# A change to a kernel

A Trainium2 kernel in raw Bass. Each change is traced through the code before it is run; then its result is given, and at the end why.

## The inputs

From the reference program:

~~~python
D_MODEL = 2048
BATCH = 1
SEQ = 512
DEPTH = 2
DEC_BATCH = 8
DEC_SEQ = 4
PAST_LEN = 2048
PAGE_SIZE = 128
N_A_LAYERS = DEPTH // 2
N_B_LAYERS = DEPTH - N_A_LAYERS
CONV_WIDTH = 3
CONV_DIM = D_MODEL
N_HEADS = 8
HEAD_DIM = D_MODEL // (2 * N_HEADS)
V_DIM = 2 * HEAD_DIM
QK_DIM = N_HEADS * 2 * HEAD_DIM
ATTN_DIM = N_HEADS * V_DIM
ROT_DIM = HEAD_DIM // 4
ROPE_THETA = 500000.0
Q_BLOCK = 128
EPS = 1e-6
LAMBDA_INITS = tuple(0.8 - 0.6 * math.exp(-0.3 * (N_A_LAYERS + j)) for j in range(N_B_LAYERS))
kernel_name = 'yoco_shortconv_diffattn_step'
_drawn_inputs = setup_inputs
def setup_inputs(seed: int = 0) -> dict:
    key = jax.random.key(seed)
    ks = jax.random.split(key, 20)
    f32 = jnp.float32
    n_pages = PAST_LEN // PAGE_SIZE
    n_used = DEC_BATCH * n_pages
    n_phys = n_used + max(1, n_used // 4)
    def nrm(k, shape, scale):
        return jax.random.normal(k, shape, f32) * scale
    def gain(k, shape):
        return 1.0 + 0.02 * jax.random.normal(k, shape, f32)
    page_table = jax.random.permutation(ks[0], n_phys)[:n_used].reshape(DEC_BATCH, n_pages).astype(jnp.int32)
    return {
        'x_prompt': nrm(ks[1], (BATCH, SEQ, D_MODEL), 1.0),
        'x_sample': nrm(ks[2], (DEC_BATCH, DEC_SEQ, D_MODEL), 1.0),
        'state_conv': nrm(ks[3], (N_A_LAYERS, DEC_BATCH, CONV_WIDTH - 1, CONV_DIM), 1.0),
        'cache_k': nrm(ks[4], (n_phys, PAGE_SIZE, N_HEADS, 2, HEAD_DIM), 1.0),
        'cache_v': nrm(ks[5], (n_phys, PAGE_SIZE, N_HEADS, V_DIM), 1.0),
        'page_table': page_table,
        'norm_a': gain(ks[6], (N_A_LAYERS, D_MODEL)),
        'w_in_a': nrm(ks[7], (N_A_LAYERS, D_MODEL, 4 * CONV_DIM), D_MODEL ** -0.5),
        'conv_w': nrm(ks[8], (N_A_LAYERS, CONV_WIDTH, CONV_DIM), CONV_WIDTH ** -0.5),
        'w_out_a': nrm(ks[9], (N_A_LAYERS, CONV_DIM, D_MODEL), CONV_DIM ** -0.5),
        'norm_kv': gain(ks[10], (D_MODEL,)),
        'w_kv': nrm(ks[11], (D_MODEL, QK_DIM + ATTN_DIM), D_MODEL ** -0.5),
        'k_norm': gain(ks[12], (HEAD_DIM,)),
        'norm_b': gain(ks[13], (N_B_LAYERS, D_MODEL)),
        'w_in_b': nrm(ks[14], (N_B_LAYERS, D_MODEL, QK_DIM + ATTN_DIM), D_MODEL ** -0.5),
        'q_norm': gain(ks[15], (N_B_LAYERS, HEAD_DIM)),
        'lam': nrm(ks[16], (N_B_LAYERS, 4, HEAD_DIM), 0.1),
        'subln_w': gain(ks[17], (N_B_LAYERS, V_DIM)),
        'w_out_b': nrm(ks[18], (N_B_LAYERS, ATTN_DIM, D_MODEL), ATTN_DIM ** -0.5),
    }
def setup_inputs(seed=0):
    import zlib
    import numpy as np
    out = dict(_drawn_inputs(seed))
    spreads = {}
    factors = {'norm_kv': 2.833, 'k_norm': 3.044, 'norm_b': 5.992, 'q_norm': 8.0, 'subln_w': 8.0}
    for name, (base, spread) in spreads.items():
        noise = np.random.default_rng([zlib.crc32(name.encode()), seed]).standard_normal(out[name].shape)
        drawn = base * np.exp(spread * noise) if base else spread * noise
        out[name] = __import__('jax').numpy.asarray(drawn.astype(out[name].dtype))
    for name, factor in factors.items():
        out[name] = (out[name] * factor).astype(out[name].dtype)
    return out
~~~

## The kernel

This version passes the check below. Parts that the changes do not touch are left out, as marked.

~~~python
import math
from contextlib import ExitStack
import concourse.bass as bass
from concourse import mybir
F32 = mybir.dt.float32
F32R = mybir.dt.float32r
I32 = mybir.dt.int32
ALU = mybir.AluOpType
ACT = mybir.ActivationFunctionType
AX = mybir.AxisListType
ds = bass.ds
P = 128
D = 2048
KT = D // P
SEQ = 512
NSEQ, NEW = 8, 4
CONV = 3
H = 8
HC = 2 * H
HD = 128
VD = 256
PAGE = 128
NPG = 16
PAST = NPG * PAGE
G = 2
GP = SEQ // G
GS = NSEQ * NEW // G
GT = GP + GS
T = G * GT
TT = SEQ // P
ROT = HD // 4
# ... lines 32 to 41 left out
class Chain:
    def __init__(self, eng, sem, base=0):
        self.eng, self.sem, self.base, self.n = eng, sem, base, 0
    def link(self, ins):
        ins.then_inc(self.sem, 1)
        self.n += 1
        self.eng.wait_ge(self.sem, self.base + self.n)
# ... lines 49 to 69 left out
def rsqrt(act, step, at, total, n, m, out, out_squared=None):
    act.activation(out, total, ACT.Ln, bias=m.EPSC[0:total.shape[0], 0:1], scale=1.0 / n).then_inc(step, 1)
    act.wait_ge(step, at + 1)
    if out_squared is not None:
        act.activation(out_squared, out, ACT.Exp, scale=-1.0).then_inc(step, 1)
    return act.activation(out, out, ACT.Exp, scale=-0.5).then_inc(step, 1)
# ... lines 76 to 84 left out
    m.ONES = sb("ones", [P, P])
# ... lines 86 to 88 left out
    m.GSUB = sb("subln_gain", [P, 2])
    m.PS = ctx.enter_context(nc.psum_tensor("psum", [P, 8, 512], F32))
    return m
def read_inputs(nc, m, d, st):
    with ExitStack() as ctx:
        def sb(name, shape, dt=F32):
            return ctx.enter_context(nc.sbuf_tensor(name, shape, dt))
        def sem(name):
            return new_sem(nc, m, name)
# ... lines 98 to 114 left out
        def _(sp):
# ... lines 116 to 128 left out
            for at, src, n in rows:
                sp.dma_start(prow[at:at + n, :], src).then_inc(par_in, 16)
        @block.gpsimd
        def _(pool):
            pool.memset(m.ONES[:, :], 1.0).then_inc(pool_step, 1)
# ... lines 134 to 158 left out
        def _(dve):
# ... lines 160 to 168 left out
            dve.tensor_tensor(lprod[:, :], m.PAR[:, LAM:LAM + 4:2], m.PAR[:, LAM + 1:LAM + 4:2],
                              ALU.mult).then_inc(lam_ready, 1)
            dve.tensor_scalar(m.GSUB[:, :], m.PAR[:, SUB:SUB + 2], 1.0 - LAM_INIT, None, ALU.mult).then_inc(dve_step, 1)
            dve.wait_ge(state_t, 1)
            dve.tensor_copy(st.STATE[:, :], m.PS[:, 5, 0:KT * GS]).then_inc(dve_step, 1)
# ... lines 174 to 177 left out
        def _(pe):
# ... lines 179 to 197 left out
            pe.matmul(m.PS[:, 4, 256:258], m.ONES[:, :], lprod[:, :], start=True, stop=True).then_inc(lam_sum, 1)
# ... lines 199 to 202 left out
def conv_in(nc, m, d, st):
    cols = [D, 2 * D, 3 * D, 0]
    NB = 4 * KT
    with ExitStack() as ctx:
        def sb(name, shape, dt=F32):
            return ctx.enter_context(nc.sbuf_tensor(name, shape, dt))
        def sem(name):
            return new_sem(nc, m, name)
# ... lines 211 to 234 left out
        def _(pool):
            with pool.Fori(0, KT) as j:
                for p in range(4):
                    pool.wait_ge(raw_in[p % 2], j * 32 + 16 * (p // 2 + 1))
                    pool.tensor_tensor(tiles(raw[p % 2][:, :]), tiles(raw[p % 2][:, :]),
                                       m.PAR[:, GA:GA + KT].unsqueeze(2).to_broadcast([P, KT, P]),
                                       ALU.mult).then_inc(scaled, 1)
        @block.scalar
        def _(act):
# ... lines 244 to 247 left out
            def body(j, last=False):
# ... lines 249 to 263 left out
                act.activation(st.YH[:, ds(j * T, T)], zs[:, :], ACT.Copy).then_inc(yh_ready, 1)
# ... lines 265 to 271 left out
        def _(dve):
# ... lines 273 to 283 left out
            def body(j, last=False):
# ... lines 285 to 287 left out
                dve.tensor_tensor(grouped(cg[:, :]), psum[0][:, :, 0:GT], grouped(st.RS2[:, :]), ALU.mult).then_inc(evacuated, 1)
# ... lines 289 to 294 left out
                for g in range(G):
                    ins = dve.tensor_tensor(us[:, 4 * g:4 * g + 4, 2:6],
# ... lines 297 to 322 left out
                dve.tensor_tensor(grouped(zs[:, :]), psum[0][:, :, 0:GT], grouped(m.RS[:, :]), ALU.mult).then_inc(evacuated, 1)
# ... lines 324 to 333 left out
                dve.tensor_tensor(grouped(zs[:, :]), psum[1][:, :, 0:GT], grouped(cg[:, :]), ALU.mult).then_inc(evacuated, 1)
# ... lines 335 to 356 left out
def conv_out(nc, m, d, st):
    with ExitStack() as ctx:
        def sb(name, shape, dt=F32):
            return ctx.enter_context(nc.sbuf_tensor(name, shape, dt))
        def sem(name):
            return new_sem(nc, m, name)
# ... lines 363 to 391 left out
        def _(act):
# ... lines 393 to 396 left out
            def body(j, last=False):
                for s in range(2):
# ... lines 399 to 401 left out
                    act.activation(m.XH[:, ds((j + s) * T, T)], x1[s][:, :], ACT.Copy).then_inc(xh_ready, 1)
# ... lines 403 to 464 left out
def project_heads(nc, m, d, st, kind):
# ... lines 466 to 470 left out
    with ExitStack() as ctx:
        def sb(name, shape, dt=F32):
            return ctx.enter_context(nc.sbuf_tensor(f"{kind}_{name}", shape, dt))
        def sem(name):
            return new_sem(nc, m, f"{kind}_{name}")
        raw = [sb(f"raw{s}", [P, D]) for s in range(2)]
        plain = [sb(f"plain{s}", [P, T]) for s in range(2)]
# ... lines 478 to 506 left out
        def _(pool):
            with pool.Fori(0, N // 2) as pair:
                for s in range(2):
                    pool.wait_ge(raw_in[s], pair * 16 + 16)
                    pool.tensor_tensor(tiles(raw[s][:, :]), tiles(raw[s][:, :]),
                                       m.PAR[:, gain:gain + KT].unsqueeze(2).to_broadcast([P, KT, P]),
                                       ALU.mult).then_inc(scaled, 1)
        @block.scalar
        def _(act):
# ... lines 516 to 528 left out
            def store_rows(n, s, slot_uses):
                if turn:
# ... lines 531 to 533 left out
                    act.activation(srows[s][:, :], m.PS[0:GS, 7, 0:G * P], ACT.Copy).then_inc(rows_ready, 1)
                    act.wait_ge(rows_ready, n * 2 + 3)
                    act.dma_start(out_p[:, :, ds(n * P, P)], rows[s][:, :].rearrange("p (t c) -> p t c", t=TT)).then_inc(rows_out[s], 16)
                    act.dma_start(out_s[:, :, ds(n * P, P)], srows[s][:, :].rearrange("p (g c) -> p g c", g=G)).then_inc(rows_out[s], 16)
# ... lines 538 to 542 left out
            def square(n, s):
                if norm:
                    act.wait_ge(evacuated, n + 3)
                    act.activation(sq[:, :], plain[s][:, :], ACT.Square).then_inc(sq_ready, 1)
                if silu:
                    act.wait_ge(evacuated, n + 3)
                    act.activation(r[s][:, :], plain[s][:, :], ACT.Exp, scale=-1.0).then_inc(ln_step, 2)
            def body(n, s):
# ... lines 551 to 554 left out
                if not isinstance(n, int) or n >= 2:
                    store_tile(n - 2, s)
                    half = (pair_of(n, s) - 1)
# ... lines 558 to 585 left out
        def _(dve):
# ... lines 587 to 591 left out
            def finish(n, s, uses):
                chain = Chain(dve, dve_step, n * (3 if silu else per))
                t, t32 = tile[s], tile[s][0:ROT, :]
                dve.wait_ge(ln_step, n * 2 + 2)
                dve.wait_ge(scratch_out[s], uses * 16 + 16)
                if turn:
                    dve.wait_ge(turned, n + 1)
# ... lines 599 to 605 stand in the diff
                chain.link(dve.scalar_tensor_tensor(out=t[:, :], in0=plain[s][:, :], scalar=m.PAR[:, ngain:ngain + 1],
                                                    in1=r[s][:, :], op0=ALU.mult, op1=ALU.mult))
                half = ROT // 2
                dve.sem_inc(granted, 1)
                chain.link(dve.stream_shuffle(swap[:, :], t32, [(i + half) % ROT for i in range(ROT)]))
                chain.link(dve.tensor_tensor(swap[:, :], swap[:, :], sin[:, :], ALU.mult))
                chain.link(dve.tensor_tensor(t32, t32, cos[:, :], ALU.mult))
                chain.link(dve.tensor_tensor(t32, t32, swap[:, :], ALU.add))
                dve.tensor_copy(keep[:, ds(n * G * GS, G * GS)].rearrange("p (g t) -> p g t", g=G),
                                grouped(t[:, :])[:, :, GP:GT]).then_inc(tile_ready, 1)
                assert chain.n == per
            def body(n, s, uses):
                if not (isinstance(n, int) and n == N - 1):
                    split_lo(n + 1, 1 - s)
                dve.wait_ge(block_done, n + 3)
                if norm or silu:
                    dve.tensor_tensor(grouped(plain[s][:, :]), psum[s][:, :, 0:GT], grouped(m.RS[:, :]), ALU.mult).then_inc(evacuated, 1)
                    if not isinstance(n, int) or n >= 1:
                        finish(n - 1, 1 - s, uses if s else uses - 1)
                else:
                    dve.wait_ge(turned, n + 1)
                    dve.tensor_tensor(grouped(tile[s][:, :]), psum[s][:, :, 0:GT], grouped(m.RS[:, :]), ALU.mult).then_inc(evacuated, 1)
# ... lines 628 to 682 left out
def attention(nc, m, d, st):
    NV = NPG + 1
# ... lines 685 to 687 left out
    NR = st.NR
    last_in = {t % NR: it for t, it in enumerate(items)}
    HQ = HC * NEW
    WQ = H * NEW
    B = 32
    NB = P // B
    NCH = D // B
    GRP = 2
    NG = NPG // GRP
    WHOLE = [1, 5, 9, 13]
    DVE_LO = [3, 7, 11, 15]
    POOL_LO = [p for p in range(NV) if p not in DVE_LO + WHOLE]
    NPARTS = 3
    PART = {p: n % NPARTS for n, p in enumerate(sorted(DVE_LO + POOL_LO))}
    with ExitStack() as ctx:
        def sb(name, shape, dt=F32):
            return ctx.enter_context(nc.sbuf_tensor(name, shape, dt))
        def sem(name):
            return new_sem(nc, m, name)
        ring = [sb(f"ring{s}", [P, D]) for s in range(NR)]
        kth = [sb(f"keys_turned{f}", [P, GRP * D // 2]) for f in range(2)]
# ... lines 709 to 711 left out
        sct = [sb(f"scores_turned{n}", [P, 2 * GRP * NB * B]) for n in range(2)]
# ... lines 713 to 723 left out
        pages = sb("page_ids", [1, NSEQ * NPG], I32)
        qh, kh, vh = sb("q_head", [P, 2 * SEQ]), sb("k_head", [P, 2 * SEQ]), sb("v_head", [P, TT * VD])
        zh = sb("z_head", [P, 2 * SEQ])
        pp = sb("prompt_probs", [P, 2 * SEQ])
        pmx, pden, pinv = sb("prompt_max", [P, 2]), sb("prompt_denom", [P, 2]), sb("prompt_inv", [P, 2])
        pwt = sb("prompt_weights_t", [P, TT * SEQ])
        o = sb("o_head", [P, 2 * SEQ])
        ro = sb("o_rms", [P, SEQ])
        orow = sb("o_rows", [WQ, D])
        ost = sb("o_sample", [P, HC * G * GS])
        page_in = [sem(f"page_in{s}") for s in range(NR)]
        ids_in, granted = sem("ids_in"), sem("b_granted")
        const_ready, const_step = sem("const2_ready"), sem("const2_step")
        cur_ready, qblk_ready = sem("cur_ready"), sem("qblk_ready")
        kt_ready, half_scored, sct_ready, moved = sem("kt_ready"), sem("half_scored"), sem("sct_ready"), sem("moved")
        moved_last = sem("moved_last")
        new_scored, max_ready, max_turned, diag_ready, max_spread = (sem("new_scored"), sem("max_ready"), sem("max_turned"),
# ... lines 741 to 744 left out
        v_hi, v_lo_pool, v_lo_dve, v_used = sem("v_hi"), sem("v_lo_pool"), sem("v_lo_dve"), sem("v_used")
        olo_ready, orow_ready, o_turned, out_taken = sem("olo_ready"), sem("orow_ready"), sem("o_turned"), sem("out_taken")
        head_in = [sem(f"head_in{n}") for n in range(4)]
        prompt_scored, prompt_maxed, prompt_exp, prompt_w = (sem("prompt_scored"), sem("prompt_maxed"), sem("prompt_exp"),
# ... lines 749 to 754 stand in the diff
        block = ctx.enter_context(nc.Block())
        KEYS = [0, 1]
        SMALL = 1
        PWT = 0
        OUT = m.PS[:, 2:6, :]
        PSC = 6
        NEWS = 0
        def in_slot(some, t):
            return len([u for u in some if u % NR == t % NR and u <= t])
        def arrived(eng, r, t):
# ... lines 765 to 777 stand in the diff
                arrived(eng, r, t)
        def split_done(eng, r, p):
            if p in WHOLE:
                eng.wait_ge(v_used, r * NV + (NV + p + 1))
            for by, sem_ in ((POOL_LO, v_lo_pool), (DVE_LO, v_lo_dve)):
                if p in by:
                    eng.wait_ge(sem_, r * len(by) + (len(by) + by.index(p) + 1))
        def page_turned(eng, i, p):
            eng.wait_ge(kt_ready, i * (2 * NPG) + (p // GRP * 2 * GRP + GRP + p % GRP + 1))
        def rows_of(p):
            return slice(0, P if p < NPG else NEW)
        def take_lo(eng, r, p, signal):
            eng.wait_ge(v_hi, r * len(PART) + (sorted(PART).index(p) + 1))
            rows = rows_of(p)
            eng.tensor_tensor(v_lo_of[PART[p]][rows, :], ring[(NPG + p) % NR][rows, :], v_hi_of[PART[p]][rows, :].bitcast(F32),
                              ALU.subtract).then_inc(signal, 1)
        def chunks(tile):
            return tile[:, :].rearrange("p (g c j) -> p g c j", g=GRP, c=NCH // 2)
        def move_scores(i, quad, blocks, put):
            for b in blocks:
                for a in range(4):
                    src = sct[quad % 2][a * B:(a + 1) * B, :].rearrange("p (g n s r) -> p n g s r", g=2, n=4, s=GRP)
                    dst = pr[b * B:(b + 1) * B, quad * 4 * HQ:(quad + 1) * 4 * HQ].rearrange(
# ... lines 801 to 805 left out
        def _(sp):
# ... lines 807 to 810 left out
            def load(what, seq, p, s):
                if p < NPG:
                    page = sp.value_load(pages[0:1, ds(seq * NPG + p, 1)], min_val=0, max_val=n_phys - 1)
                    src = (cache_k if what == "k" else cache_v)[ds(page, 1), :, :].rearrange("o p n -> (o p) n")
                    dst = ring[s][:, :]
                else:
                    src = new_v[ds(seq, 1), :, :].rearrange("o t n -> (o t) n")
                    dst = ring[s][0:NEW, :]
                sp.sem_inc(granted, 1)
                sp.dma_start(dst, src).then_inc(page_in[s], 16)
# ... lines 821 to 826 left out
            with sp.Fori(0, NSEQ - 1) as r:
                for t, (what, p) in enumerate(items):
# ... lines 829 to 831 left out
                    if t < NR:
                        split_done(sp, r - 1, last_in[s][1])
                    elif items[t - NR][0] == "k":
                        page_turned(sp, r + 1, items[t - NR][1])
                    else:
                        split_done(sp, r, items[t - NR][1])
                    load(what, r + 1 if what == "k" else r, p, s)
            for t, (_, p) in enumerate(items):
                if t >= NPG:
                    if t - NR >= NPG:
                        split_done(sp, NSEQ - 1, p - NR)
                    else:
                        split_done(sp, NSEQ - 2, last_in[t % NR][1])
                    load("v", NSEQ - 1, p, t % NR)
        @block.gpsimd
        def _(pool):
            def take_cur(i):
# ... lines 849 to 855 stand in the diff
            take_cur(0)
            pool.wait_ge(const_step, 3)
            pool.affine_select(out=mask_new[:, :], in_=mask_new[:, :], compare_op=ALU.is_ge, fill=BIG, base=0,
# ... lines 859 to 883 stand in the diff
                act.activation(wst[:, :].rearrange("p (g w) -> p g w", g=NPG)[:, :, 0:WQ],
                               wt[:, :].rearrange("p (g w) -> p g w", g=NPG), ACT.Copy).then_inc(whi_ready, 1)
            def move(i, quad, blocks=range(NB)):
                act.wait_ge(sct_ready, i * NG + (2 * quad + 2))
                move_scores(i, quad, blocks, lambda out, in_: act.activation(out, in_, ACT.Copy)).then_inc(moved, 1)
# ... lines 889 to 892 left out
            def value_hi(r, p):
# ... lines 894 to 901 left out
                act.activation(v_hi_of[PART[p]][rows, :], ring[(NPG + p) % NR][rows, :], ACT.Copy).then_inc(v_hi, 1)
            def prompt_exps(r, qb):
                n = (qb + 1) * P
                act.wait_ge(prompt_maxed, r * TT + (qb + 1))
# ... lines 906 to 908 left out
            def prompt_weights(r, qb):
                act.wait_ge(prompt_turned, r * TT + (qb + 1))
                act.activation(pwt[:, :].rearrange("p (b t) -> p b t", b=TT)[:, 0:qb + 1, qb * P:(qb + 1) * P],
                               m.PS[:, PWT, 0:(qb + 1) * P].rearrange("p (b t) -> p b t", t=P), ACT.Copy).then_inc(prompt_wt, 1)
            def with_values(r, nxt):
                def hi(*these):
                    for p in these:
                        value_hi(r, p)
                hi(0, 2, 3)
                if nxt:
                    move(r + 1, 3, (0, 1))
                prompt_exps(r, 0)
                hi(4, 6, 7)
                prompt_weights(r, 0)
                prompt_exps(r, 1)
                hi(8, 10)
                prompt_weights(r, 1)
                prompt_exps(r, 2)
                hi(11, 12)
                if nxt:
                    softmax_exp(r + 1)
                prompt_weights(r, 2)
                prompt_exps(r, 3)
                hi(14, 15)
                prompt_weights(r, 3)
# ... lines 934 to 965 stand in the diff
                dve.wait_ge(half_scored, i * (2 * NG) + (2 * g + 4))
                if g >= 4 and g % 2 == 0:
                    dve.wait_ge(moved, i * 4 + (g // 2 - 1))
                w = 4 * GRP * B
                dve.transpose(sct[(g // 2) % 2][:, (g % 2) * w:(g % 2 + 1) * w], m.PS[:, KEYS[g % 2], 0:w]).then_inc(sct_ready, 1)
            def weights_lo(r):
                dve.tensor_copy(wtf[:, :].rearrange("p (g w) -> p g w", w=WQ),
                                wt[:, :].rearrange("p (g w) -> p g w", w=WQ)[:, WHOLE[0]:NPG:4, :])
                dve.wait_ge(whi_ready, r + 1)
                ws = wst[:, :].rearrange("p (g w) -> p g w", g=NPG)
# ... lines 976 to 982 stand in the diff
                        ins = dve.tensor_copy(
# ... lines 984 to 1000 stand in the diff
            def soft_new(i, chain):
                dve.wait_ge(new_scored, i + 1)
                dve.tensor_tensor(prn[:, :].rearrange("p (m q) -> p m q", q=NEW),
                                  m.PS[0:NEW, NEWS, 0:HQ].rearrange("p (m q) -> p m q", q=NEW),
                                  mask_new[:, :].unsqueeze(1).to_broadcast([NEW, HC, NEW]), ALU.add).then_inc(max_ready, 1)
            def soft_max(i, chain):
                dve.wait_ge(sct_ready, i * NG + NG)
# ... lines 1008 to 1011 left out
            def soft_diag(i, chain):
                dve.wait_ge(max_turned, i + 1)
                chain.link(dve.tensor_reduce(mc[:, :], m.PS[0:HQ, SMALL, P:2 * P + NEW], AX.X, ALU.max))
                dve.tensor_scalar(mdiag[:, :], m.IDENT[0:HQ, 0:HQ], mc[:, 0:1], None, ALU.mult).then_inc(diag_ready, 1)
            def soft_shift(i, chain):
                dve.wait_ge(max_spread, i + 1)
                chain.link(dve.tensor_copy(mb[:, :], m.PS[:, SMALL, 320:320 + HQ]))
                dve.tensor_tensor(pr3, pr3, mb[:, :].unsqueeze(1).to_broadcast([P, NPG, HQ]), ALU.subtract).then_inc(shifted, 1)
# ... lines 1020 to 1023 left out
            def soft_weights(i, chain):
# ... lines 1025 to 1035 left out
                chain.link(dve.tensor_tensor(pr4[:, :, :, 1, :], pr4[:, :, :, 1, :],
                                             inv4[:, :, 1, :].unsqueeze(1).to_broadcast([P, NPG, H, NEW]), ALU.mult))
# ... lines 1038 to 1041 left out
            def prompt_max(r, qb, chain):
                n = (qb + 1) * P
                dve.wait_ge(prompt_scored, r * TT + (qb + 1))
                for c in range(2):
                    dg = m.PS[:, PSC + c, qb * P:n]
                    ins = dve.tensor_tensor(dg, dg, mask_diag[:, :], ALU.add)
                chain.link(ins)
                chain.link(dve.tensor_reduce(pmx[:, :], m.PS[:, PSC:PSC + 2, 0:n], AX.X, ALU.max))
                dve.tensor_scalar(pmx[:, :], pmx[:, :], -SCALE, None, ALU.mult).then_inc(prompt_maxed, 1)
            def prompt_mix(r, qb, chain):
                n = (qb + 1) * P
                dve.wait_ge(prompt_exp, r * (2 * TT) + (2 * qb + 2))
                chain.link(dve.reciprocal(pinv[:, :], pden[:, :]))
                chain.link(dve.tensor_scalar(pp[:, SEQ:SEQ + n], pp[:, SEQ:SEQ + n], pinv[:, 1:2], m.NLAM[:, 0:1],
# ... lines 1056 to 1063 stand in the diff
                        SOFT[n](r + 1, soft)
                step(0)
                prompt_max(r, 0, prompt)
                step(1)
                take_lo(dve, r, 3, v_lo_dve)
                prompt_mix(r, 0, prompt)
                step(2)
                prompt_max(r, 1, prompt)
                take_lo(dve, r, 7, v_lo_dve)
                prompt_mix(r, 1, prompt)
                step(3)
                prompt_max(r, 2, prompt)
                take_lo(dve, r, 11, v_lo_dve)
                prompt_mix(r, 2, prompt)
                prompt_max(r, 3, prompt)
                step(4)
                prompt_mix(r, 3, prompt)
                step(5)
# ... lines 1082 to 1101 stand in the diff
                        ost[:, :].rearrange("p (m t) -> p m t", t=G * GS)[:, 2 * h:2 * h + 2, ds(r * NEW, NEW)],
                        m.PS[:, 2, :].rearrange("p (m w) -> p m w", w=WQ)[:, 2 * h:2 * h + 2, h * NEW:(h + 1) * NEW])
# ... lines 1104 to 1121 stand in the diff
            z4 = st.ZS[:, :].rearrange("p (h e t) -> p h e t", h=H, e=2)
# ... lines 1123 to 1130 stand in the diff
            def with_keys(i):
                pe.wait_ge(qblk_ready, i + 1)
                for g in range(NG):
                    if g >= 2:
                        pe.wait_ge(sct_ready, i * NG + (g - 1))
                    for half in range(2):
                        pe.wait_ge(kt_ready, i * (2 * NPG) + 2 * GRP * g + GRP * (half + 1))
                        for a in range(4):
                            for n in (2 * half, 2 * half + 1):
                                hc = 4 * n + a
                                for c in range(4):
                                    last = pe.matmul(m.PS[a * B:(a + 1) * B, KEYS[g % 2], n * GRP * B:(n + 1) * GRP * B],
                                                     qblk[:, (hc * 4 + c) * B:(hc * 4 + c + 1) * B],
                                                     chunks(kth[half])[:, :, (hc * 4 + c) % (NCH // 2), :],
                                                     start=(c == 0), stop=(c == 3), skip_group_check=True)
                        last.then_inc(half_scored, 1)
                pe.wait_ge(sct_ready, i * NG + (NG - 1))
                for hc in range(HC):
                    last = pe.matmul(m.PS[0:NEW, NEWS, hc * NEW:(hc + 1) * NEW], kcur[:, hc * NEW:(hc + 1) * NEW],
                                     qcur[:, hc * NEW:(hc + 1) * NEW], start=True, stop=True)
                last.then_inc(new_scored, 1)
            def turn_max(i):
                pe.wait_ge(max_ready, i * 2 + 2)
                pe.sem_inc(wait_taken, 1)
                pe.transpose(m.PS[0:HQ, SMALL, P:2 * P], mx[:, :], m.IDENT[:, :])
                pe.transpose(m.PS[0:HQ, SMALL, 2 * P:2 * P + NEW], prn[:, :], m.IDENT[0:NEW, 0:NEW]).then_inc(max_turned, 1)
            def spread_max(i):
                pe.wait_ge(diag_ready, i + 1)
                pe.matmul(m.PS[:, SMALL, 320:320 + HQ], m.ONES[0:HQ, :], mdiag[:, :], start=True, stop=True).then_inc(max_spread, 1)
            def sum_probs(i):
                pe.wait_ge(den_ready, i + 1)
                pe.matmul(m.PS[:, SMALL, 384:384 + HQ], m.ONES[:, :], den[:, :], start=True, stop=False)
# ... lines 1163 to 1168 stand in the diff
                    pe.wait_ge(prompt_exp, r * (2 * TT) + 2 * qb)
                for c in range(2):
                    last = pe.matmul(m.PS[:, PSC + c, 0:(qb + 1) * P], qh[:, c * SEQ + qb * P:c * SEQ + (qb + 1) * P],
                                     kh[:, c * SEQ:c * SEQ + (qb + 1) * P], start=True, stop=True)
                last.then_inc(prompt_scored, 1)
            def prompt_turn(r, qb, nxt):
                pe.wait_ge(prompt_w, r * TT + (qb + 1))
                if qb == 0 and nxt:
                    pe.wait_ge(max_ready, r * 2 + 3)
                if qb:
                    pe.wait_ge(prompt_wt, r * TT + qb)
                for kb in range(qb + 1):
                    last = pe.transpose(m.PS[:, PWT, kb * P:(kb + 1) * P], pp[:, kb * P:(kb + 1) * P], m.IDENT[:, :])
                last.then_inc(prompt_turned, 1)
            def prompt_out(r):
                pe.wait_ge(prompt_wt, r * TT + TT)
                for e in range(2):
                    for kb in range(TT):
                        last = pe.matmul(m.PS[:, PSC + e, kb * P:SEQ], vh[:, kb * VD + e * P:kb * VD + (e + 1) * P],
                                         pwt[:, kb * SEQ + kb * P:(kb + 1) * SEQ], start=(kb == 0), stop=(kb == TT - 1),
                                         skip_group_check=True)
                last.then_inc(o_done, 1)
# ... lines 1191 to 1197 stand in the diff
                prompt_scores(r, 0)
                pe.wait_ge(weights_ready, r + 1)
                pe.wait_ge(out_taken, r + 1)
                for p in range(NV):
                    if p in WHOLE:
                        value_arrived(pe, r, p)
                        w = wtf[:, WHOLE.index(p) * WQ:(WHOLE.index(p) + 1) * WQ]
                        for c in range(4):
                            last = pe.matmul(OUT[0:WQ, c, :], w, ring[(NPG + p) % NR][:, c * 512:(c + 1) * 512],
                                             start=False, stop=False, skip_group_check=True)
                    else:
                        split_done(pe, r, p)
                        w = wst[:, p * 2 * WQ:(p + 1) * 2 * WQ] if p < NPG else wstn[:, :]
                        for c in range(4):
                            for part in (v_hi_of, v_lo_of):
                                last = pe.matmul(OUT[0:2 * WQ, c, :], w, part[PART[p]][rows_of(p), c * 512:(c + 1) * 512],
                                                 start=(p == 0 and part is v_hi_of), stop=(p == NPG and part is v_lo_of),
                                                 skip_group_check=True)
                    last.then_inc(v_used, 1)
                    if p == 2 and nxt:
                        turn_max(r + 1)
                    if p in (2, 5, 8):
                        prompt_scores(r, (2, 5, 8).index(p) + 1)
                    if p in (3, 6, 9, 12):
                        prompt_turn(r, (3, 6, 9, 12).index(p), nxt)
                    if p == 4 and nxt:
                        spread_max(r + 1)
                    if p == 10 and nxt:
# ... lines 1226 to 1232 stand in the diff
                for t in range(HC):
                    last = pe.transpose(m.PS[:, 2, t * WQ:(t + 1) * WQ], orow[:, t * P:(t + 1) * P], m.IDENT[0:WQ, 0:WQ])
                last.then_inc(o_turned, 1)
            pe.sem_inc(half_scored, 2)
            pe.sem_inc(o_done, 1)
            pe.sem_inc(v_used, NV)
            with_keys(0)
# ... lines 1240 to 1242 left out
            with pe.Fori(0, NSEQ - 1) as r:
                with_keys(r + 1)
                with_values(r, True)
            with_values(NSEQ - 1, False)
            pe.wait_ge(fin_sq, 1)
            for e in range(2):
                last = pe.matmul(m.PS[:, 2, 0:H * G * GS], m.ONES[:, :],
                                 pr[:, 0:HC * G * GS].rearrange("p (h e t) -> p h e t", h=H, e=2)[:, :, e, :],
                                 start=(e == 0), stop=(e == 1))
            last.then_inc(fin_sum, 1)
def project_out(nc, m, d, st):
    with ExitStack() as ctx:
        def sb(name, shape, dt=F32):
            return ctx.enter_context(nc.sbuf_tensor(name, shape, dt))
        def sem(name):
            return new_sem(nc, m, name)
# ... lines 1259 to 1277 left out
        def _(sp):
            for s in range(2):
                sp.dma_start(ys[s][:, :], d["y_scratch"][s]).then_inc(y_in[s], 16)
# ... lines 1281 to 1283 left out
            for k in range(2, KT):
                sp.wait_ge(yl_ready, k - 1)
                sp.dma_start(ys[k % 2][:, :], d["y_scratch"][k]).then_inc(y_in[k % 2], 16)
# ... lines 1287 to 1296 left out
        def _(act):
# ... lines 1298 to 1301 left out
            def store(n):
# ... lines 1303 to 1305 left out
                act.activation(srows[:, :], m.PS[0:GS, 7, 0:G * P], ACT.Copy).then_inc(rows_ready, 1)
                act.wait_ge(rows_ready, n * 2 + 3)
                act.dma_start(out_p[:, :, ds(n * P, P)], rows[:, :].rearrange("p (t c) -> p t c", t=TT)).then_inc(rows_out, 16)
                act.dma_start(out_s[:, :, ds(n * P, P)], srows[:, :].rearrange("p (g c) -> p g c", g=G)).then_inc(rows_out, 16)
# ... lines 1310 to 1391 left out
def build(nc, d):
    with ExitStack() as ctx:
# ... lines 1394 to 1397 left out
        st.QS, st.KS, st.ZS = (ctx.enter_context(nc.sbuf_tensor(f"{name}_sample", [P, HC * G * GS], F32)) for name in "qkz")
        with ExitStack() as x:
# ... lines 1400 to 1402 left out
            with ExitStack() as a:
                st.RS2 = a.enter_context(nc.sbuf_tensor("rs_squared", [P, T], F32))
                st.STATE = a.enter_context(nc.sbuf_tensor("state", [P, KT * GS], F32))
                read_inputs(nc, m, d, st)
                st.YH = a.enter_context(nc.sbuf_tensor("y_hi", [P, KT * T], F32R))
                st.YL = a.enter_context(nc.sbuf_tensor("y_lo", [P, KT * T], F32R))
# ... lines 1409 to 1416 left out
        st.YS = ctx.enter_context(nc.sbuf_tensor("y_sample", [P, HC * G * GS], F32))
        st.NR = 7
# ... lines 1419 to 1459 left out
~~~

## The check

Each version is built for the chip and then run in the instruction-level simulator with its race detector on. The run must end, and the outputs must be finite and agree with the reference within bounds. A version can fail by a data race, a semaphore race, a deadlock, NaN or inf, wrong values, a read of memory that it has not written, or a refusal by the build. The simulator fills memory that was never written with NaN and refuses most reads of bytes that still belong to an earlier tile.

## Change 1, to the kernel above

~~~diff
--- before.py
+++ after.py
@@ -599,7 +599,8 @@
                 if silu:
                     chain.link(dve.tensor_scalar(r[s][:, :], r[s][:, :], 1.0, None, ALU.add))
                     chain.link(dve.reciprocal(r[s][:, :], r[s][:, :]))
-                    chain.link(dve.tensor_tensor(t[:, :], plain[s][:, :], r[s][:, :], ALU.mult))
+                    chain.link(dve.scalar_tensor_tensor(out=t[:, :], in0=plain[s][:, :], scalar=m.GSUB[:, s:s + 1],
+                                                        in1=r[s][:, :], op0=ALU.mult, op1=ALU.mult))
                     dve.tensor_copy(keep[:, ds(n * G * GS, G * GS)].rearrange("p (g t) -> p g t", g=G),
                                     grouped(t[:, :])[:, :, GP:GT]).then_inc(tile_ready, 1)
                     return
@@ -749,6 +750,7 @@
                                                              sem("prompt_w"))
         prompt_turned, prompt_wt, o_done, o_taken = sem("prompt_turned"), sem("prompt_wt"), sem("o_done"), sem("o_taken")
         osq_ready, osq_sum, o_ln, y_ready, y_out = sem("osq_ready"), sem("osq_sum"), sem("o_ln"), sem("y_ready"), sem("y_out")
+        normed, y_stored = sem("normed"), sem("y_stored")
         dve_soft, dve_prompt, dve_tail = sem("b_dve_soft"), sem("b_dve_prompt"), sem("b_dve_tail")
         wait_taken = sem("wait_taken")
         fin_sq, fin_sum, fin_r = sem("fin_sq"), sem("fin_sum"), sem("fin_r")
@@ -765,13 +767,13 @@
             first = in_slot(range(NPG), t + NR * len(items))
             eng.wait_ge(page_in[t % NR], r * (16 * len(range(t % NR, len(items), NR))) + 16 * (first + t // NR + 1))
         def key_arrived(eng, i, p):
-            if isinstance(i, int):
+            if isinstance(i, int) and i == 0:
                 eng.wait_ge(page_in[p % NR], 16 * (p // NR + 1))
             else:
                 arrived(eng, i - 1, p)
         def value_arrived(eng, r, p):
             t = NPG + p
-            if isinstance(r, int):
+            if isinstance(r, int) and r == NSEQ - 1:
                 before = in_slot(range(NPG), t + NR * len(items)) + (NSEQ - 1) * len(range(t % NR, len(items), NR))
                 eng.wait_ge(page_in[t % NR], 16 * (before + in_slot(range(NPG, len(items)), t)))
             else:
@@ -849,7 +851,24 @@
                 for dst, src in ((qcur, st.QS), (kcur, st.KS)):
                     pool.tensor_copy(dst[:, :].rearrange("p (m t) -> p m t", t=NEW),
                                      src[:, :].rearrange("p (m t) -> p m t", t=G * GS)[:, :, ds(i * NEW, NEW)]).then_inc(cur_ready, 1)
+            def lo_parts(r):
+                for p in POOL_LO:
+                    take_lo(pool, r, p, v_lo_pool)
+            def gate(r):
+                pool.wait_ge(head_in[2], r * 16 + 16)
+                pool.wait_ge(o_ln, r * 2 + 4)
+                o3 = o[:, :].rearrange("p (e t) -> p e t", e=2)
+                pool.tensor_tensor(o3, o3, ro[:, :].unsqueeze(1).to_broadcast([P, 2, SEQ]), ALU.mult).then_inc(normed, 1)
+                pool.wait_ge(normed, r + 1)
+                pool.tensor_tensor(o[:, :], o[:, :], zh[:, :], ALU.mult).then_inc(y_ready, 1)
+                pool.wait_ge(y_ready, r + 2)
+                pool.sem_inc(wait_taken, 1)
+                pool.dma_start(d["y_scratch"].rearrange("m p t -> p m t")[:, ds(r * 2, 2), :], o3).then_inc(y_out, 16)
+                pool.wait_ge(y_out, r * 16 + 16)
+                pool.sem_inc(y_stored, 1)
             pool.sem_inc(v_lo_pool, len(POOL_LO))
+            pool.sem_inc(y_ready, 1)
+            pool.sem_inc(y_stored, 1)
             pool.memset(mask_new[:, :], 0.0).then_inc(const_step, 1)
             pool.memset(mask_diag[:, :], 0.0).then_inc(const_step, 1)
             pool.memset(qblk[:, :], 0.0).then_inc(const_step, 1)
@@ -859,25 +878,35 @@
                                pattern=[[1, NEW]], channel_multiplier=-1).then_inc(const_ready, 1)
             pool.affine_select(out=mask_diag[:, :], in_=mask_diag[:, :], compare_op=ALU.is_ge, fill=BIG, base=0,
                                pattern=[[-1, P]], channel_multiplier=1).then_inc(const_ready, 1)
-            with pool.Fori(0, NSEQ - 1) as r:
-                pool.wait_ge(new_scored, r + 1)
-                take_cur(r + 1)
-                for p in POOL_LO:
-                    take_lo(pool, r, p, v_lo_pool)
-            for p in POOL_LO:
-                take_lo(pool, NSEQ - 1, p, v_lo_pool)
+            pool.wait_ge(new_scored, 1)
+            take_cur(1)
+            with pool.Fori(0, NSEQ - 2) as r:
+                lo_parts(r)
+                pool.wait_ge(new_scored, r + 2)
+                take_cur(r + 2)
+                gate(r)
+            for r in range(NSEQ - 2, NSEQ):
+                lo_parts(r)
+                gate(r)
         @block.scalar
         def _(act):
-            def load_head(r):
-                act.wait_ge(o_done, r + 1)
-                for n, (dst, src) in enumerate(((qh, d["q_scratch"]), (kh, d["k_scratch"]), (zh, d["z_scratch"]))):
-                    if n == 2:
-                        act.wait_ge(y_ready, r + 1)
+            def load_head(r, n):
+                if n < 3:
+                    dst, src = ((qh, d["q_scratch"]), (kh, d["k_scratch"]), (zh, d["z_scratch"]))[n]
                     act.dma_start(dst[:, :].rearrange("p (c t) -> p c t", c=2),
                                   src.rearrange("m p t -> p m t")[:, ds(r * 2, 2), :]).then_inc(head_in[n], 16)
-                act.dma_start(vh[:, :].rearrange("p (t e) -> p t e", t=TT),
-                              d["new_v_prompt"].rearrange("o (t p) h e -> p (o t) (h e)", p=P)[:, :, ds(r * VD, VD)]
-                              ).then_inc(head_in[3], 16)
+                else:
+                    act.dma_start(vh[:, :].rearrange("p (t e) -> p t e", t=TT),
+                                  d["new_v_prompt"].rearrange("o (t p) h e -> p (o t) (h e)", p=P)[:, :, ds(r * VD, VD)]
+                                  ).then_inc(head_in[3], 16)
+            def start_run(r):
+                act.wait_ge(o_done, r + 1)
+                for n in (0, 1, 3):
+                    load_head(r, n)
+                weights_hi(r)
+            def load_gate(r):
+                act.wait_ge(y_ready, r + 1)
+                load_head(r, 2)
             def weights_hi(r):
                 act.wait_ge(wt_ready, r + 1)
                 act.activation(wstn[:, 0:WQ], wtn[:, :], ACT.Copy)
@@ -934,32 +963,29 @@
                 hi(16)
                 act.wait_ge(o_taken, r + 1)
                 act.activation(pp[:, :], o[:, :], ACT.Square).then_inc(osq_ready, 1)
-                act.wait_ge(osq_sum, r + 1)
-                rsqrt(act, o_ln, r * 2, m.PS[:, SMALL, 0:SEQ], VD, m, ro[:, :])
                 act.wait_ge(v_used, r * NV + 2 * NV)
                 act.activation(orow[:, :].rearrange("p (c n) -> p c n", c=4), m.PS[WQ:2 * WQ, 2:6, :], ACT.Copy).then_inc(olo_ready, 1)
-                act.wait_ge(y_ready, r + 2)
-                act.dma_start(d["y_scratch"].rearrange("m p t -> p m t")[:, ds(r * 2, 2), :],
-                              o[:, :].rearrange("p (e t) -> p e t", e=2)).then_inc(y_out, 16)
-            act.sem_inc(y_out, 16)
+                act.wait_ge(osq_sum, r + 1)
+                rsqrt(act, o_ln, r * 2 + 2, m.PS[:, PSC, :], VD, m, ro[:, :])
+            act.sem_inc(o_ln, 2)
             for quad in range(3):
                 move(0, quad)
             move(0, 3, (0, 1))
             softmax_exp(0)
             with act.Fori(0, NSEQ - 1) as r:
-                load_head(r)
-                weights_hi(r)
+                start_run(r)
                 for quad in range(3):
                     move(r + 1, quad)
+                    if quad == 0:
+                        load_gate(r)
                 with_values(r, True)
-            load_head(NSEQ - 1)
-            weights_hi(NSEQ - 1)
+            start_run(NSEQ - 1)
+            load_gate(NSEQ - 1)
             with_values(NSEQ - 1, False)
             act.wait_ge(out_taken, NSEQ + 1)
             act.activation(pr[:, 0:HC * G * GS], ost[:, :], ACT.Square).then_inc(fin_sq, 1)
             act.wait_ge(fin_sum, 1)
             rsqrt(act, fin_r, 0, m.PS[:, 2, 0:H * G * GS], VD, m, ro[:, 0:H * G * GS])
-            act.wait_ge(y_out, NSEQ * 16 + 16)
         @block.vector
         def _(dve):
             def turn_scores(i, g):
@@ -976,7 +1002,7 @@
                 dve.tensor_tensor(wstn[:, WQ:2 * WQ], wtn[:, :], wstn[:, 0:WQ].bitcast(F32), ALU.subtract)
                 dve.tensor_tensor(ws[:, :, WQ:2 * WQ], wt[:, :].rearrange("p (g w) -> p g w", g=NPG),
                                   ws[:, :, 0:WQ].bitcast(F32), ALU.subtract).then_inc(weights_ready, 1)
-            def with_keys(i):
+            def lay_queries(i):
                 dve.wait_ge(cur_ready, i * 2 + 2)
                 for b in range(NB):
                     for c in range(4):
@@ -984,17 +1010,19 @@
                             qblk[b * B:(b + 1) * B, :].rearrange("p (m c b q) -> p m c b q", m=HC, c=4, b=8)[:, :, c, b, :],
                             qcur[c * B:(c + 1) * B, :].rearrange("p (m q) -> p m q", m=HC))
                 ins.then_inc(qblk_ready, 1)
-                for g in range(NG):
-                    for half in range(2):
-                        for p in range(g * GRP, (g + 1) * GRP):
-                            key_arrived(dve, i, p)
-                            dve.wait_ge(half_scored, i * (2 * NG) + (2 * g + half + 1))
-                            n = D // 2
-                            dve.transpose(kth[half][:, (p % GRP) * n:(p % GRP + 1) * n],
-                                          ring[p % NR][:, half * n:(half + 1) * n]).then_inc(kt_ready, 1)
-                    if g >= 1:
-                        turn_scores(i, g - 1)
-                    if g == 1 and not isinstance(i, int):
+            def turn_keys(i, g):
+                n = D // 2
+                for half in range(2):
+                    for p in range(g * GRP, (g + 1) * GRP):
+                        key_arrived(dve, i, p)
+                        dve.wait_ge(half_scored, i * (2 * NG) + (2 * g + half + 1))
+                        dve.transpose(kth[half][:, (p % GRP) * n:(p % GRP + 1) * n],
+                                      ring[p % NR][:, half * n:(half + 1) * n]).then_inc(kt_ready, 1)
+            def with_keys(i):
+                for g in range(1, NG):
+                    turn_keys(i, g)
+                    turn_scores(i, g - 1)
+                    if g == 1 and not (isinstance(i, int) and i == 0):
                         weights_lo(i - 1)
                 turn_scores(i, NG - 1)
             pr3 = pr[:, :].rearrange("p (g c) -> p g c", c=HQ)
@@ -1056,8 +1084,8 @@
                                              ALU.mult, ALU.mult))
                 dve.scalar_tensor_tensor(out=pp[:, 0:n], in0=pp[:, 0:n], scalar=pinv[:, 0:1], in1=pp[:, SEQ:SEQ + n],
                                          op0=ALU.mult, op1=ALU.add).then_inc(prompt_w, 1)
-            PROMPT_LINKS = 4 * TT + 3
-            def with_values(r, nxt):
+            PROMPT_LINKS = 4 * TT
+            def with_values(r, nxt, after):
                 soft, prompt = Chain(dve, dve_soft, r * SOFT_LINKS + SOFT_LINKS), Chain(dve, dve_prompt, r * PROMPT_LINKS)
                 def step(n):
                     if nxt:
@@ -1082,20 +1110,16 @@
                 take_lo(dve, r, 15, v_lo_dve)
                 assert not nxt or soft.n == SOFT_LINKS
                 dve.wait_ge(o_done, r + 2)
-                dve.wait_ge(y_out, r * 16 + 16)
+                dve.wait_ge(y_stored, r + 1)
                 dve.tensor_copy(o[:, :].rearrange("p (e t) -> p e t", e=2), m.PS[:, PSC:PSC + 2, :]).then_inc(o_taken, 1)
-                dve.wait_ge(head_in[2], r * 16 + 16)
-                dve.wait_ge(o_ln, r * 2 + 2)
-                for e in range(2):
-                    oe = o[:, e * SEQ:(e + 1) * SEQ]
-                    prompt.link(dve.scalar_tensor_tensor(out=oe, in0=oe, scalar=m.GSUB[:, e:e + 1], in1=ro[:, :],
-                                                         op0=ALU.mult, op1=ALU.mult))
-                prompt.link(dve.tensor_tensor(o[:, :], o[:, :], zh[:, :], ALU.mult))
                 assert prompt.n == PROMPT_LINKS
-                dve.sem_inc(y_ready, 1)
+                if after:
+                    turn_keys(r + 2, 0)
                 dve.wait_ge(olo_ready, r + 1)
                 dve.tensor_tensor(orow[:, :].rearrange("p (c n) -> p c n", c=4), m.PS[0:WQ, 2:6, :],
                                   orow[:, :].rearrange("p (c n) -> p c n", c=4), ALU.add).then_inc(orow_ready, 1)
+                if after:
+                    lay_queries(r + 2)
                 dve.wait_ge(o_turned, r + 1)
                 for h in range(H):
                     ins = dve.tensor_copy(
@@ -1104,18 +1128,23 @@
                 ins.then_inc(out_taken, 1)
             dve.sem_inc(v_lo_dve, len(DVE_LO))
             dve.sem_inc(out_taken, 1)
-            dve.sem_inc(y_ready, 1)
             dve.wait_ge(const_step, 3)
             dve.wait_ge(const_ready, 2)
+            lay_queries(0)
+            turn_keys(0, 0)
             with_keys(0)
             first_soft = Chain(dve, dve_soft)
             for n in range(len(SOFT)):
                 SOFT[n](0, first_soft)
-            with dve.Fori(0, NSEQ - 1) as r:
+            turn_keys(1, 0)
+            lay_queries(1)
+            with dve.Fori(0, NSEQ - 2) as r:
                 with_keys(r + 1)
-                with_values(r, True)
+                with_values(r, True, True)
+            with_keys(NSEQ - 1)
+            with_values(NSEQ - 2, True, False)
             weights_lo(NSEQ - 1)
-            with_values(NSEQ - 1, False)
+            with_values(NSEQ - 1, False, False)
             tail = Chain(dve, dve_tail)
             dve.wait_ge(fin_r, 2)
             o4 = ost[:, :].rearrange("p (h e t) -> p h e t", h=H, e=2)
@@ -1123,8 +1152,7 @@
             y4 = st.YS[:, :].rearrange("p (h e t) -> p h e t", h=H, e=2)
             r3 = ro[:, 0:H * G * GS].rearrange("p (h t) -> p h t", h=H)
             for e in range(2):
-                tail.link(dve.scalar_tensor_tensor(out=y4[:, :, e, :], in0=o4[:, :, e, :], scalar=m.GSUB[:, e:e + 1],
-                                                   in1=r3, op0=ALU.mult, op1=ALU.mult))
+                tail.link(dve.tensor_tensor(y4[:, :, e, :], o4[:, :, e, :], r3, ALU.mult))
                 tail.link(dve.tensor_tensor(y4[:, :, e, :], y4[:, :, e, :], z4[:, :, e, :], ALU.mult))
         @block.tensor
         def _(pe):
@@ -1163,6 +1191,7 @@
                 pe.matmul(m.PS[:, SMALL, 384:384 + HQ], m.ONES[0:NEW, :], prn[:, :], start=False, stop=True).then_inc(den_sum, 1)
             def prompt_scores(r, qb):
                 if qb == 0:
+                    pe.wait_ge(o_ln, r * 2 + 1)
                     for n in (0, 1, 3):
                         pe.wait_ge(head_in[n], r * 16 + 16)
                 else:
@@ -1191,7 +1220,7 @@
             def prompt_squares(r):
                 pe.wait_ge(osq_ready, r + 1)
                 for e in range(2):
-                    last = pe.matmul(m.PS[:, SMALL, :], m.ONES[:, :], pp[:, e * SEQ:(e + 1) * SEQ],
+                    last = pe.matmul(m.PS[:, PSC, :], m.ONES[:, :], pp[:, e * SEQ:(e + 1) * SEQ],
                                      start=(e == 0), stop=(e == 1))
                 last.then_inc(osq_sum, 1)
             def with_values(r, nxt):
@@ -1226,7 +1255,7 @@
                         sum_probs(r + 1)
                     if p == 13:
                         prompt_out(r)
-                    if p == 15:
+                    if p == 16:
                         prompt_squares(r)
                 pe.wait_ge(orow_ready, r + 1)
                 pe.sem_inc(wait_taken, 1)
~~~

### Trace

**1. The diff, hunk by hunk.**
- `finish` (silu): `t = plain*r` becomes `plain*GSUB[:, s]*r`.
- New semaphores `normed`, `y_stored`.
- `key_arrived` and `value_arrived`: the special case is kept for `i == 0` and `r == NSEQ - 1` only.
- Pool: `lo_parts`, `gate` (products into `o` from `ro` and `zh`, then the store to `y_scratch`), initial increments, loop over `NSEQ - 2`.
- Scalar: `load_head` split into `start_run` and `load_gate`; squares read from `PSC` (bank 6), `o_ln` based at 2; the y store and its waits removed.
- Vector: `with_keys` split into `lay_queries` and `turn_keys`; the gate removed; keys and queries of `r + 2` prepared inside `with_values(r)`; `PROMPT_LINKS` is 4*TT.
- Tail: the gain is dropped from `y4`.
- Tensor: `o_ln` wait in `prompt_scores`, squares into `PSC`, at p == 16.

**2. The gain.** Is GSUB applied once, with the right half? Tile n of z is head n//2, half n%2. `finish(n - 1, 1 - s, ...)` passes a slot whose parity is the tile's, so `GSUB[:, s:s + 1]` is half e. The product goes to the scratch and to `keep`, so both gate and tail receive it through z, and both old multiplications are gone. `m.GSUB` is written in `read_inputs`. The chain still has three links, matching `n * (3 if silu else per)`.

**3. Arrivals.** `turn_keys(1, 0)` with integer 1 takes `arrived(eng, 0, p)`: initial keys of the slot plus `p // NR + 1` loads, which is iteration 0 of the sync loop. Integer 7 takes `arrived(6, p)`, the last loop trip. Integer 0 keeps the first load. Value run 7 keeps its own count. These agree.

**4. Early keys: can Vector block forever?** In `with_values(0)`, `turn_keys(2, 0)` waits `half_scored` 33 and 34; the total after `with_keys(1)` is 2 + 32 = 34, and Tensor finishes that before `with_values(0)`. It needs key pages 0 and 1 of sequence 2, in slots 0 and 1. Their last occupants are items 28 and 29, value pages 12 and 13. Page 12 is released by Pool's `lo_parts(0)`, page 13 by `v_used`, raised at p == 13. Neither depends on Vector's later instructions, since its own `take_lo` calls are already issued. No cycle forms.

**5. Early queries.** `lay_queries(2)` waits `cur_ready` 6, raised by `take_cur(2)` after `new_scored` 2, so `with_keys(1)` has finished reading `qblk`. Pool runs `take_cur(r + 2)` before `gate(r)`. In all `take_cur` covers 0, 1, then 2 to 7; `lay_queries` covers the same. `weights_lo` runs for 0 to 6 in `with_keys(1..7)` and for 7 explicitly.

**6. Chain count.** Each query block has two links in `prompt_max` and two in `prompt_mix`: 4*4 = 16 = `4 * TT`.

**7. Bank 6.** `prompt_out` writes banks 6 and 7, Vector copies them to `o` and raises `o_taken`, Scalar squares into `pp`, Tensor waits `osq_ready` before writing bank 6. Scalar's Ln raises `o_ln` from 2r+2 to 2r+3. `prompt_scores(r, 0)` waits 2r+1, which is the Ln of run r−1; for r = 0 the initial 2 suffices. Tensor therefore cannot write bank 6 under that Ln. Scalar waits `v_used` before `osq_sum`, but Tensor raises the last `v_used` ahead of `prompt_squares`, so this order closes too.

**8. `zh` and `o`.** `load_gate(r)` waits `y_ready` r+1: the initial one plus gates 0 to r−1, so `zh` has been read. Gate(r−1) needs `o_ln` of run r−1, already issued on Scalar, and `new_scored` r+1, which precedes `with_values(r)`. Vector overwrites `o` only after `y_stored` r+1, the initial one plus stores 0 to r−1, each raised after `pool.wait_ge(y_out, r * 16 + 16)`. The store waits `y_ready` r+2, its own second product. A DMA issued from Pool for a plain copy is allowed, and the products are SBUF only, as the Trainium skill's PSUM page demands of GpSimd.

**9. Semaphores.** `o_ln` is raised only by Scalar, in sequence; `y_ready`, `normed` and `y_stored` only by Pool. `wait_taken` is raised by Tensor and Pool, but no printed line waits on it. Nothing ambiguous is visible.

**10. `ro` within the loop.** Scalar writes `ro` in run r by `rsqrt(act, o_ln, r * 2 + 2, ..., ro[:, :])`. Pool's `gate(r - 1)` reads `ro`. Scalar earlier passed `load_gate(r)`, whose wait on `y_ready` r+1 covers gate(r−1). For run 7, `load_gate(NSEQ - 1)` waits 8, covering gate(6). So the eight loop writes are ordered.

**11. `ro` after the loop.** A ninth writer exists: `rsqrt(act, fin_r, 0, m.PS[:, 2, 0:H * G * GS], VD, m, ro[:, 0:H * G * GS])`. It writes columns 0 to 255 of `ro`, first by Ln, then in place by Exp. Pool's `gate(7)` reads all 512 columns in `pool.tensor_tensor(o3, o3, ro[:, :].unsqueeze(1)...)`. What orders that read before this write?
- Scalar's preceding waits are `out_taken` NSEQ + 1 and `fin_sum` 1.
- `out_taken` comes from Vector's `with_values(7)`, whose waits there are `o_done`, `y_stored` 8 (stores 0 to 6), `olo_ready` and `o_turned`, plus the score, value and prompt semaphores. None is raised by gate(7).
- `fin_sum` comes from Tensor after `fin_sq`, raised by Scalar itself. Tensor waits for nothing from gate(7) either; `split_done` there reaches back to Pool's `lo_parts(7)`, which precedes the gate in Pool's order.
- `normed` is waited on by Pool alone; `y_ready` 9 and `y_stored` 9 by no other engine.

Before the change the reader of `ro` was Vector, in `with_values(NSEQ - 1)` ahead of its `out_taken` increment, so the same wait covered it. Moving the reader to Pool removed that cover, and the old final `y_out` wait stood after the `rsqrt` anyway. The architecture page of the Trainium skill says engines run in parallel and synchronize only through semaphores. The read and the overwrite are therefore unordered.

**12. Would the values show it?** Pool starts after `o_ln` 18, while Scalar must still pass through Vector's sum, the transposes and the copies to `ost`. The read may well finish first in time, so values may be right; the missing order remains.

**13. The block's end.** Pool waits `y_out` 128 itself, so the last y store lands before Pool leaves the block.

**14. Weighing.** Deadlock, counts, bank 6 and the gain all close. One fault stands: Pool's gate(7) read of `ro` against Scalar's final write of columns 0 to 255, with no semaphore path between them. It rests on printed lines and holds whatever the timing, so the forecast is that the race detector reports it.

Verdict before the run: it fails with a data race (chance of passing: 6 in 100).

### Result

The version failed with a data race.

~~~text
RaceCondition: Single-core race (core 0)
WRITE(o_rms) without proper synchronization with prior op READ(o_rms) which is Pool instruction #286, but this WRITE is only synchronized with Pool instructions through #285.
Prior Instruction I-6502 :  PL TensorTensor wait:S[o_ln]>=18 out=[dt.float32@o_head_set:[[1024, 128], [1, 1024]]] in=[dt.float32@o_head_set:[[1024, 128], [1, 1024]], dt.float32@o_rms_set:[[512, 128], [0, 2], [1, 512]]] op=AluOpType.mult  update:S[normed]++1
Current Instruction I-6997 : ACT Activation wait:S[fin_sum]>=1 out=[dt.float32@o_rms_set:[[512, 128], [1, 256]]] in=[dt.float32@psum_set+1024:[[4096, 128], [1, 256]], dt.float32@eps_set:[[1, 128], [1, 1]], 0.00390625, 0] func=ActivationFunctionType.Ln  update:S[fin_r]++1
~~~

## Trying a fix

Step 11 already found this. The message's READ(o_rms), Pool #286 behind `o_ln` 18, is the first product of gate(7), and the WRITE is Scalar's Ln behind `fin_sum` 1 over 256 columns. Scalar needs a wait on `normed`, which that very read raises to `NSEQ`.

~~~diff
--- before.py
+++ after.py
@@ -985,4 +985,5 @@
             act.wait_ge(out_taken, NSEQ + 1)
             act.activation(pr[:, 0:HC * G * GS], ost[:, :], ACT.Square).then_inc(fin_sq, 1)
+            act.wait_ge(normed, NSEQ)
             act.wait_ge(fin_sum, 1)
             rsqrt(act, fin_r, 0, m.PS[:, 2, 0:H * G * GS], VD, m, ro[:, 0:H * G * GS])
~~~

`normed` starts at 0 and gains one per gate, so 8 means that gate(7) has read `ro`; both final activations come after. No ninth increment exists. Pool needs only `o_ln` 18, the eighth `zh` load, and its own earlier work, all issued by Scalar before this wait, so no cycle forms. The loop writes of `ro` already follow `y_ready`. What remains is a fault that the stop near the end hid, in the tail or a later phase. Chance of passing: 90 in 100.

The patched version passed the check.

The run confirms that the wait on `normed` closes the race in the simulator; the patched version was not run on a chip. It cures the fault with the single order needed, and gives up only an overlap of the last gate's first product with the final `rsqrt`. The forecast's "all issued by Scalar before this wait" is false of Pool's "own earlier work": Pool issues that itself. The hidden fault it feared did not show.

## Why change 1 failed

Rule, from the message and the code: an overwrite needs a semaphore path from the earlier reader on another engine.

In the passing kernel Vector read `ro` before its own last `out_taken` increment, and Scalar's wait for that increment protected the final `rsqrt`.

The Trainium skill's architecture page calls unsynchronized concurrent access a real hazard. Whether the overwrite would ever overtake the read on a chip was not run.

The trace in hindsight. Step 11 decided it, and the message names that very pair. Step 12 overstates Pool's head start: Scalar now raises `olo_ready` before the `rsqrt` that brings `o_ln` to 18, so Vector's sum, the transposes and the copies to `ost` need not come after it. The counts recompute: `half_scored` 34, `y_ready` 8 before the last gate load, `y_out` 128, `o_ln` 18, 16 prompt links.

Step 2 did not see the call that finishes the last z tile, and steps 3 and 4 leaned on the order of `items`; that call and the definition of `items` are in left-out lines. Step 12's doubt about values is not settled by the failing run. The patched version's pass shows that in the simulator the other rearrangements, the gain included, hold together; no run tested one of them alone.

To carry over. When a buffer's reader moves to another engine, list every later writer of that buffer, those after the loop included, and check that each one's waits reach the new reader's last access rather than the old one's.
